# A change to a kernel

A Trainium2 kernel in raw Bass. Each change is traced through the code before it is run; then its result is given, and at the end why.

## The inputs

From the reference program:

~~~python
D_MODEL = 1024
BATCH = 1
SEQ = 512
DEPTH = 1
DA_HEADS = 8
DA_DH = 64
DA_QK = DA_HEADS * 2 * DA_DH
DA_V = DA_HEADS * 2 * DA_DH
DA_QBLOCK = 128
ROPE_THETA = 10000.0
GDN_HEADS = 8
GDN_DK = 128
GDN_DV = 128
GDN_QK = GDN_HEADS * GDN_DK
GDN_VW = GDN_HEADS * GDN_DV
GDN_CONV_DIM = 2 * GDN_QK + GDN_VW
CONV_K = 5
GDN_CHUNK = 64
N_EXPERTS = 16
EXPERT_FF = 2048
CAP_FACTOR = 2
NORM_EPS = 1e-6
IN_WIDTH = 2 * DA_QK + DA_V + GDN_CONV_DIM + GDN_VW + 4 * GDN_HEADS + 2 * D_MODEL
CHUNK = 64
Q_BLOCK = 128
A_HEADS = 4
A_HEAD_DIM = 128
A_WIDTH = A_HEADS * A_HEAD_DIM
A_KV_RANK = 128
IDX_HEADS = 8
IDX_DIM = 64
TOPK_MAX = 256
B_HEADS = 4
B_KEY_DIM = 128
B_VAL_DIM = 128
B_WIDTH = B_HEADS * B_VAL_DIM
B_FORGET = B_HEADS * B_KEY_DIM
D_MIX = A_WIDTH + B_WIDTH
REL_BUCKETS = 32
REL_MAX_DIST = 256
DEEPNORM_ALPHA = (2.0 * DEPTH) ** 0.25
DEEPNORM_BETA = (8.0 * DEPTH) ** -0.25
LN_EPS = 1e-5
RMS_EPS = 1e-6
D_IN_PROJ = int(sum(n for _, n in _SPLITS))
def setup_inputs(seed=0):
    out = dict(first_inputs(seed))
    for name, value in second_inputs(seed + 1).items():
        if name != "x":
            out[name + "_2"] = value
    return out
def setup_inputs(seed=0):
    import zlib
    import numpy as np
    out = dict(_drawn_inputs(seed))
    spreads = {}
    factors = {'gdn_norm_w': 5.323,
     'lambda_q1': 5.717,
     'lambda_k1': 8.0,
     'subln_w': 4.576,
     'norm2_w': 4.173,
     'norm_f_w': 2.734,
     'w_uk_2': 3.175,
     'kv_norm_g_2': 8.0,
     'rel_bias_2': 8.0,
     'lb_logits_2': 4.594,
     'hgrn_norm_g_2': 5.81,
     'ln_b_2': 2.87}
    for name, (base, spread) in spreads.items():
        noise = np.random.default_rng([zlib.crc32(name.encode()), seed]).standard_normal(out[name].shape)
        drawn = base * np.exp(spread * noise) if base else spread * noise
        out[name] = __import__('jax').numpy.asarray(drawn.astype(out[name].dtype))
    for name, factor in factors.items():
        out[name] = (out[name] * factor).astype(out[name].dtype)
    return out
~~~

## The kernel

This version passes the check below. Parts that the changes do not touch are left out, as marked.

~~~python
import math
from contextlib import ExitStack
import numpy as np
import concourse.bass as bass
from concourse import mybir
F32 = mybir.dt.float32
ALU = mybir.AluOpType
ACT = mybir.ActivationFunctionType
AX = mybir.AxisListType.X
P = 128
S = 512
NT = S // P
D = 1024
KD = D // P
HEADS = 8
# ... lines 16 to 69 left out
class Chain:
    def __init__(self, eng, own, counts):
        self.eng, self.own, self.counts = eng, own, counts
    def __call__(self, ins, sem=None, last=True):
# ... lines 74 to 77 left out
        if last:
            self.eng.wait_ge(sem, self.counts[key])
def build(nc, io):
    ctx = ExitStack()
    counts = {}
    with ctx:
        def sb(name, cols):
            return ctx.enter_context(nc.sbuf_tensor(name, [P, cols], F32))
# ... lines 86 to 99 left out
        up = [tab[:, T_UP + n * P:T_UP + (n + 1) * P] for n in range(NL)]
        iota = tab[:, T_IOTA:T_IOTA + CAP]
        X = sb("X", NT * D)
# ... lines 103 to 154 left out
        def load_slab(eng, slot, src, cols):
            k = src.shape[0] // P
            dst = SLB[slot][:, 0:k * cols].rearrange("p (k n) -> p k n", k=k)
            eng.dma_start(dst, src.rearrange("(k p) n -> p k n", p=P)).then_inc(slab_in[slot], 16)
            slab_n[slot] += 16
            return slab_in[slot], slab_n[slot]
        def slab(slot, k=KD, cols=512):
            return SLB[slot][:, 0:k * cols].rearrange("p (k n) -> p k n", k=k)
# ... lines 163 to 184 left out
        LO, HI, KLO, KHI = slice(0, H2), slice(H2, S), slice(0, K2), slice(K2, KD)
# ... lines 186 to 190 left out
        def left_of(src, s1, s2, s3, s4):
            return {M1: src[:, KLO, LO], M2: src[:, KHI, LO], M3: s4, M4: src[:, KHI, HI], M5: s1, M6: s2, M7: s3}
# ... lines 193 to 206 left out
        with nc.Block() as block:
            @block.sync
            def _(sp):
                def tile(t):
                    sp.dma_start(x3[:, t, :], io["x"][0, t * P:(t + 1) * P, :]).then_inc(tile_in[t], 16)
                def weights(i):
                    g = SLABS1[i]
                    src = w_in[:, g * 512:(g + 1) * 512]
                    if i:
                        load_slab(sp, i % 4, src, 512)
                        return
                    src = src.rearrange("(k p) n -> p k n", p=P)
                    sp.dma_start(slab(0)[:, 0:4, :], src[:, 0:4, :]).then_inc(first_half, 16)
                    tile(1)
                    sp.dma_start(slab(0)[:, 4:8, :], src[:, 4:8, :]).then_inc(slab_in[0], 16)
# ... lines 222 to 233 left out
                for name, n in (("norm1_w", 8), ("norm2_w", 8), ("subln_w", 1), ("gdn_norm_w", 1),
                                ("lb_logits_2", 8), ("hgrn_norm_g_2", 4)):
                    src = io[name]
                    src = src.rearrange("l (k p) -> (l k) p", p=P)
                    sp.dma_start(rows[at_row:at_row + n, P:2 * P], src).then_inc(rows_in, 16)
# ... lines 239 to 268 left out
            def _(pe):
# ... lines 270 to 298 left out
                def product(i, p):
# ... lines 300 to 308 left out
                    elif p == M6:
                        pe.wait_ge(st_sum, 2)
                        pe.wait_ge(st_t, 4 * i + 2)
                    elif p == M2:
                        pe.wait_ge(st_act, 2 * i + 1)
                    elif p == M7:
# ... lines 315 to 317 left out
                    elif p == M5:
                        pe.wait_ge(st_act, 2 * i + 2)
                    elif p == M4:
# ... lines 321 to 325 left out
                    for g in range(2):
                        cols = slice(g * P, (g + 1) * P)
                        for k in range(K2):
                            lhs, rhs = (w[:, k, cols], x_[:, k, :]) if i < NST - 1 else (x_[:, k, cols], w[:, k, :])
# ... lines 330 to 340 left out
            def _(act):
                a = A()
                nc.scalar.preload_act_table_set("natural_log_exp_and_others")
                def tile(t):
# ... lines 345 to 348 left out
                    rsqrt(a, stat[:, 8 + t:9 + t], stat[:, t:t + 1], 1.0 / D, tile_rstd)
# ... lines 350 to 477 left out
            def _(pe):
                def scores(n):
# ... lines 480 to 482 left out
                    elif n:
# ... lines 484 to 487 left out
                    for m_ in range(2):
                        rows_ = slice(64 * m_, 64 * m_ + 64)
# ... lines 490 to 640 left out
        inv = {n: sem("w_" + n) for n in ("gram", "kd", "src", "cols", "diff", "exp", "fac", "rows", "kk", "kt")}
        NC3 = 3 * HEADS
        SEQ = [u for i in range(HEADS) for u in (HEADS + i, i, 2 * HEADS + i)]
        POS = {u: p for p, u in enumerate(SEQ)}
# ... lines 645 to 660 left out
        grow = nc.dram_tensor("grow", [P, P], F32, kind="Internal").ap()
        Q32 = [slice(32 * b, 32 * b + 32) for b in range(4)]
# ... lines 663 to 666 left out
        EXTRA = [(kind, j) for kind, order in (("attn", range(KD)), ("gate", range(KD)), ("z", (0, 1, 2, 3, 5, 6, 4, 7))) for j in order]
        cut = [wab_[:, i * P:(i + 1) * P] for i in range(2)]
# ... lines 669 to 671 left out
        with nc.Block() as block:
            @block.gpsimd
            def _(pool):
# ... lines 675 to 683 left out
                for d, own, other in ((0, left, right_), (1, right_, left)):
                    g(gp.tensor_scalar(of_d(own, d), of_d(beta, d), 1.0, None, ALU.mult))
                    g(gp.memset(of_d(other, d), 1.0), inv["src"] if d else None)
# ... lines 687 to 690 left out
                pool.wait_ge(inv["cols"], 2)
# ... lines 692 to 699 left out
            def _(sp):
# ... lines 701 to 714 left out
                for i in range(HEADS):
                    matrix_rows(i)
                    if i == 3:
                        sp.wait_ge(inv["cols"], 2)
                        sp.dma_start(grow, trow).then_inc(inv["rows"], 16)
            @block.tensor
            def _(pe):
# ... lines 722 to 739 left out
                def sums(u):
# ... lines 741 to 745 left out
                    if n == 5:
                        pe.wait_ge(inv["cols"], 2)
                    pe.matmul(PS[4 + n % 2][:, :], ones, sq[n % 2], start=True, stop=True).then_inc(ss3, 1)
                def turn(u):
                    n = AT[u]
                    if u in NTH:
                        pe.wait_ge(qk_norm, NTH[u] + 1)
                        src = gk[:, u - HEADS, :]
                    else:
                        pe.wait_ge(silu_done, POS[u] + 1)
                        src = conv[POS[u] % 3]
# ... lines 757 to 760 left out
                    for t in range(NT):
                        m = pe.transpose(PS[6 + n % 2][:, t * P:(t + 1) * P], src[:, t * P:(t + 1) * P], ident)
# ... lines 763 to 772 left out
                def turn_factors():
                    pe.wait_ge(inv["src"], 1)
                    for a_ in range(3):
                        for r in (slice(0, 64), slice(64, 128)):
# ... lines 777 to 800 left out
            def _(act):
# ... lines 802 to 818 left out
                for p, u in enumerate(SEQ):
# ... lines 820 to 833 left out
                    elif p % 3 == 2:
# ... lines 835 to 838 left out
                        if i == 3:
                            a(cp(tcol, PS[5][:, 128:320], ACT.Copy), inv["cols"])
                            a(cp(trow, PS[5][:, 320:448], ACT.Copy), inv["cols"])
# ... lines 842 to 848 left out
            def _(dve):
                v = V()
                tt, stt = nc.vector.tensor_tensor, nc.vector.scalar_tensor_tensor
                def convolve(p):
# ... lines 853 to 856 left out
                    if p >= 3:
                        if SEQ[p - 3] in NTH:
                            dve.wait_ge(qk_norm, NTH[SEQ[p - 3]] + 1)
                        elif SEQ[p - 3] < HEADS:
# ... lines 861 to 913 left out
        names = ("zero", "lt_ready", "y_ready", "y_out", "upper_read", "x32", "xd_act", "xd_dve", "xop", "x64",
                 "gk_done", "gq_done", "row_read", "diff_ready", "qe_ready", "dec_ready", "ba_ready", "qd_ready", "AT_ready", "qk_ready",
                 "P_done", "P_ready", "XO_done", "XO_ready", "XOT_done", "XOT_ready", "wP_done", "wP_ready", "XX_done", "XL_ready",
                 "ks_done", "bv_ready", "rr_ready", "vn_done", "vn_ready", "vs_ready", "o_done", "s_done",
# ... lines 918 to 950 left out
        BLK = (slice(0, 64), slice(64, 128))
# ... lines 952 to 960 left out
        spent.extend([p3_done, conv_done, silu_done, sq3, ss3, rstd3, qk_norm, tr3, tr3_evac, *pre.values(),
                      *[inv[n] for n in ("gram", "kd", "src", "cols", "diff", "exp", "kk")]])
        with nc.Block() as block:
            @block.sync
            def _(sp):
                def load_piece(m):
                    kind, j = EXTRA[m]
                    if kind == "attn":
                        src = wpa[:, j * P:(j + 1) * P]
                    else:
                        c0 = (GATE_A if kind == "gate" else ZG) + j * P
                        src = w_in[:, c0:c0 + P]
# ... lines 973 to 976 left out
                    sp.dma_start(piece[m % 2], src.rearrange("(k p) n -> p k n", p=P)).then_inc(piece_in[m % 2], 16)
                def rows(n):
                    for q, d, c, heads, B, W in each(n):
# ... lines 980 to 983 left out
                        src = grow[mats(c, d, heads):mats(c, d, heads) + 4, :]
                        sp.dma_start(flat(B["RW"]), src.rearrange("(o h) t -> o (h t)", o=1).to_broadcast([P, 512])).then_inc(row_in[d], 16)
                    for q, d, c, heads, B, W in each(n):
# ... lines 987 to 990 left out
                        src = grow[64 + mats(c, d, heads):68 + mats(c, d, heads), :]
                        sp.dma_start(flat(B["BR"]), src.rearrange("(o h) t -> o (h t)", o=1).to_broadcast([P, 512])).then_inc(brow_in[d], 16)
# ... lines 993 to 1026 left out
            def _(pe):
                def project(m, to, lo=0, hi=KD):
                    if lo == 0:
                        pe.wait_ge(piece_in[m % 2], 16 * (m // 2 + 1))
                    src = oaT if EXTRA[m][0] == "attn" else hT
                    order = (*range(KD // 2, KD), *range(KD // 2)) if m == KD - 1 else range(lo, hi)
                    for k in order:
                        m_ = pe.matmul(to[:, :], piece[m % 2][:, k, :], src[:, k, :], start=(k == order[0] and lo == 0), stop=(k == order[-1] and hi == KD))
# ... lines 1035 to 1041 left out
                def more(n, i):
                    if SHARE[n] == 1 and n < len(PAIRS):
                        filler(EX0[n], *((0, KD // 2), (KD // 2, KD))[i])
                    elif extra(n, i) is not None:
# ... lines 1046 to 1059 left out
                def gram_q(n):
                    for q, d, c, heads, B, W in each(n):
                        if n:
                            pe.wait_ge(E4["qk_ready"], q - 1)
                        for i, h in enumerate(heads):
                            cs = slice(c * P, (c + 1) * P)
# ... lines 1066 to 1114 left out
                def scan_bank_free(n, q):
                    if n == 0:
                        pe.wait_ge(E4["ex_out"], KD)
                    elif goes_on(n - 1):
# ... lines 1119 to 1140 left out
                def scan_o(n):
                    for q, d, c, heads, B, W in each(n):
# ... lines 1143 to 1150 left out
                        m.then_inc(E4["o_done"], 1)
# ... lines 1152 to 1196 left out
            def _(act):
# ... lines 1198 to 1216 left out
                def decays(n):
# ... lines 1218 to 1222 left out
                    for q, d, c, heads, B, W in each(n):
                        act.wait_ge(E4["o_done"], q - 3)
                        a(cp(W["QD"], B["RW"], ACT.Exp), E4["dec_ready"])
                def diagonal(n):
                    for q, d, c, heads, B, W in each(n):
                        if d:
# ... lines 1229 to 1231 left out
                            elif n >= 2:
# ... lines 1233 to 1317 left out
            def _(dve):
# ... lines 1319 to 1333 left out
                def outputs(n):
                    for q, d, c, heads, B, W in each(n):
                        o = ogT[:, heads[0]:heads[0] + 4, c * P:(c + 1) * P]
                        dve.wait_ge(E4["o_done"], q + 1)
# ... lines 1338 to 1373 left out
                def diagonal(n):
                    for q, d, c, heads, B, W in each(n):
# ... lines 1376 to 1385 left out
                        elif n >= 2:
# ... lines 1387 to 1409 left out
                v(tt(EL, KT, EL, ALU.mult), E4["lt_ready"])
                for j in range(31):
                    ni, nj = 31 - j, j + 1
                    t_ = sub[:, 0:2 * ni * nj].rearrange("p (b i c) -> p b i c", b=2, i=ni)
                    v(tt(t_, Lv[:, j, :, nj:32].unsqueeze(3).to_broadcast([P, 2, ni, nj]),
                         Yv[:, :, j, 0:nj].unsqueeze(2).to_broadcast([P, 2, ni, nj]), ALU.mult))
                    v(tt(Yv[:, :, nj:32, 0:nj], Yv[:, :, nj:32, 0:nj], t_, ALU.subtract), E4["y_ready"] if j + 2 in FINAL else None)
                exponents(0)
                products(0)
                diagonal(0)
                filled(KD)
                for n in range(len(PAIRS) + 1):
                    now, scan, ahead = n < len(PAIRS), n >= 1, n + 1 < len(PAIRS)
                    if scan:
                        right(n - 1)
                    if now:
                        joined(n)
                    more(n, 0)
                    if now:
                        joined_T(n)
                    if scan:
                        outputs(n - 1)
                    if ahead:
                        exponents(n + 1)
                    if now:
                        corner(n)
                    if scan and goes_on(n - 1):
                        states(n - 1)
                    if ahead:
                        products(n + 1)
                        diagonal(n + 1)
                    more(n, 1)
            gate5, merge5, m5, out5 = [sem(n) for n in ("gate5", "merge5", "m5", "out5")]
            q_sum, q_wt, q_t, q_done, q_act, q_dve = [sem(n) for n in ("q_sum", "q_wt", "q_t", "q_done", "q_act", "q_dve")]
            wpg, wo = io["w_proj_gdn"][0], io["w_out"][0]
            w5 = [(7, (slab_in[7], slab_n[7]))]
            sg = SL[2][:, :].rearrange("p (k s) -> p k s", k=KD)
            nt = SL[0][:, :].rearrange("p (k s) -> p k s", k=KD)
            NQ = 4
            SLOT5 = (7, 5, 6, 4)
            sum5 = [[quarter(reg, i) for i in range(4)] for reg in (X, HT)]
            wsum5 = [[quarter(reg, at_ + i) for i in range(2)] for reg, at_ in ((SL[1], 0), (SL[1], 2), (R[5], 0), (R[5], 0))]
            ORDER5 = [(M1, M2, M6, M7, M5, M4, M3)] + [tuple(range(SEVEN))] * (NQ - 1)
            def done5(i, p):
                return SEVEN * i + ORDER5[i].index(p) + 1
            gate_pr = R[5][:, 2048:4096].rearrange("p (u s) -> p u s", u=4)
            def turned_left(src, s1, s2, s3, s4):
                return {M1: src[:, KLO, HI], M2: src[:, KHI, HI], M3: s4, M4: src[:, KHI, LO], M5: s1, M6: s2, M7: s3}
            left5 = [left_of(hT, *sum5[0]), turned_left(ogT, *sum5[1])]
            def tokens5(i, row):
                return (LO, HI)[row if i < 2 else 1 - row]
            def dest5(i, row, col):
                dst = sg[:, 4 * i:4 * i + 4, :] if i < 2 else gate_pr
                return dst[:, 2 * col:2 * col + 2, tokens5(i, row)]
            EVICT5 = (("11", "sixth", "seventh", "22", "21", "12"), ("sixth", "seventh", "22", "21", "12"),
                      ("sixth", "11", "seventh", "22", "21", "12"), ("sixth", "11", "seventh", "22", "21", "12"))
            def dve5(i, what):
                return sum(len(e) for e in EVICT5[:i]) + EVICT5[i].index(what) + 1
            def act5(i, what):
                return i + 1 + (i > 1 or what == "11")
            n2row = R[4][:, 3072:4096]
            h2 = R[5][:, :].rearrange("p (t d) -> p t d", t=NT)
            Sel = [R[4][:, 2048 + i * 512:2560 + i * 512].rearrange("p (t n) -> p t n", t=NT) for i in range(2)]
            NPAIR = NE // 2
            XC = [R[4][:, i * 1024:(i + 1) * 1024].rearrange("p (k n) -> p k n", k=KD) for i in range(2)]
            junk2 = R[4][:, 2048:3072]
            affT, mx8 = R[4][0:NE, 2048:2560], R[4][0:NE, 2560:2568]
            posT = R[4][0:NE, 3072:3584]
            STc = R[4][:, 3072:3584].rearrange("p (t n) -> p t n", t=NT)
            SelW = R[4][:, 3584:4096].rearrange("p (t n) -> p t n", t=NT)
            SG = [HT[:, 0:512], HT[:, 512:1024]]
            H = HT[:, 1024:2048].rearrange("p (j n) -> p j n", j=2)
            HTE = HT[:, 2048:3072].rearrange("p (c n) -> p c n", c=8)
            YP = HT[:, 3072:4096]
            wr = wab_[:, 0:KD * NE].rearrange("p (k e) -> p k e", k=KD)
            lg, posm = sa, G
# ... lines 1486 to 1492 stand in the diff
            NR = len(RING)
            PER = 12
            DOWN = (0, 2, 1, 3)
            ring_in = [sem(f"ring_in{i}") for i in range(NR)]
            first_bank = lambda c: PS[(4, 5, 6, 7, 2, 3, 4, 5)[c]][:, 0:P]
            GB, UB, TB, DB, OB = (PS[0], PS[1]), (PS[2], PS[3]), PS[4], PS[5], (PS[6], PS[7])
            w2 = io["w_in_2"][0]
            PROJ2 = [("b_f", B_F), ("b_q", B_Q), ("a_iq", A_IQ), ("b_i", B_I), ("a_q", A_Q), ("a_gate", A_GATE), ("b_gate", B_GATE)]
            MISC = P + 64 + 8
            wm = R[3][:, 0:KD * MISC].rearrange("p (k n) -> p k n", k=KD)
            nfrow = R[1][:, 0:D]
            consts_in = sem("consts_in")
            w_uk = tab[:, T_LE:T_LE + 512].rearrange("p (h r) -> p h r", h=4)
            onehot = R[1][0:32, 2560:2560 + REL]
            rb = R[1][0:32, 3200:3204]
            kvrow = stat128
            def load2(eng, i):
                name, c0 = PROJ2[i]
                load_slab(eng, i % 2, w2[:, c0:c0 + 512], 512)
                after2[i] = slab_n[i % 2]
            after2 = {}
            quarter_in = []
            def free_ring(eng, buf):
                eng.wait_ge(E7["used"], max(r for r in range(NE * PER) if RING[r % NR] is buf) + 1)
            def expert_slab(eng, r):
                x, part = r // PER, r % PER
                if part < 8:
                    w, rows, f0 = (w_gate, w_up)[part // 4], 256, part % 4 * 256
# ... lines 1521 to 1532 stand in the diff
                for k in range(4):
                    eng.dma_start(RING[r % NR][:, k * D:(k + 1) * D], src[:, k * D:(k + 1) * D]).then_inc(slab_in[4 + k], 16)
                    slab_n[4 + k] += 16
                    quarter_in.append((slab_in[4 + k], slab_n[4 + k]))
            spent.extend([inv["fac"], inv["rows"], inv["kt"], *piece_in, first_done, *row_in, *brow_in,
                          *[E4[n] for n in E4 if n not in ("qq4", "sq4", "ss4", "rstd4", "og_ready")]])
            @block.sync
            def _(sp):
                halves = lambda src, n: src[:, n * 512:(n + 1) * 512]
                sp.wait_ge(E4["o_done"], 2 * len(PAIRS))
                sp.dma_start(wr, io["w_router"][0].rearrange("(k p) e -> p k e", p=P)).then_inc(E6["wr"], 16)
                for slot, src in ((5, halves(w_in[:, GATE_G:GATE_G + D], 1)), (6, halves(wpg, 0)), (4, halves(wpg, 1)),
                                  (0, halves(wo, 0)), (1, halves(wo, 1))):
                    if slot == 4:
                        sp.wait_ge(E4["sq4"], HEADS)
                    elif slot == 0:
                        sp.wait_ge(E4["og_ready"], HEADS)
                    elif slot == 1:
                        sp.wait_ge(q_done, 2 * SEVEN)
                    w5.append((slot, load_slab(sp, slot, src, 512)))
                sp.dma_start(x3, io["x"][0].rearrange("(t p) d -> p t d", p=P)).then_inc(x_in, 16)
                for r in range(NE * PER):
                    if r == 0:
                        sp.wait_ge(q_done, NQ * SEVEN)
                    elif r == 2:
                        sp.dma_start(n2row, io["norm2_w"].to_broadcast([P, D])).then_inc(E6["n2"], 16)
                    elif r == 4:
                        sp.wait_ge(merge5, KD)
                    elif r == 5:
                        sp.wait_ge(m5, 2 * NT)
                    elif r >= NR + 4:
                        sp.wait_ge(E7["used"], r - NR + 1)
                    expert_slab(sp, r)
                free_ring(sp, R[1])
                sp.dma_start(nfrow, io["norm_f_w"].unsqueeze(0).to_broadcast([P, D])).then_inc(consts_in, 16)
                sp.dma_start(onehot, io["table"][0:32, T_BUCKET:T_BUCKET + REL]).then_inc(consts_in, 16)
                sp.dma_start(rb, io["rel_bias_2"]).then_inc(consts_in, 16)
                sp.dma_start(kvrow, io["kv_norm_g_2"].to_broadcast([P, P])).then_inc(consts_in, 16)
                sp.dma_start(w_uk, io["w_uk_2"][0].rearrange("h d r -> d h r")).then_inc(consts_in, 16)
                free_ring(sp, R[3])
                for to, c, n in ((0, A_CKV, P), (P, A_IK, 64), (P + 64, A_IW, 8)):
                    sp.dma_start(wm[:, :, to:to + n], w2[:, c:c + n].rearrange("(k p) n -> p k n", p=P)).then_inc(consts_in, 16)
            @block.gpsimd
            def _(pool):
                g = G_()
                sub = nc.gpsimd.tensor_tensor
                for i in (2, 3):
                    slot, (sm, val) = w5[i]
                    w = slab(slot)
                    t1_, t2_ = wsum5[i]
                    pool.wait_ge(sm, val)
                    if i == 3:
                        pool.wait_ge(q_done, done5(2, M5))
                    else:
                        pool.wait_ge(E4["og_ready"], HEADS)
                    g(sub(t1_, w[:, KLO, HI], w[:, KLO, LO], ALU.subtract), q_t)
                    g(sub(t2_, w[:, KHI, HI], t1_, ALU.subtract), q_t)
                    g(sub(w[:, KLO, HI], w[:, KHI, HI], w[:, KLO, HI], ALU.subtract), q_t)
                    pool.wait_ge(q_done, done5(i, M1))
                    g(sub(w[:, KLO, LO], w[:, KHI, LO], t2_, ALU.subtract), q_t)
                clear_spent(pool)
                g(nc.gpsimd.memset(gl[:, 63:64], 0.0))
                clean.append((pool_link, counts[id(pool_link)]))
            @block.tensor
            def _(pe):
                def sums(h):
                    pe.wait_ge(E4["sq4"], h + 1)
                    if h >= 4:
                        pe.wait_ge(E4["rstd4"], h - 3)
                    pe.matmul(PS[4 + h % 4][:, :], ones, nt[:, h, :], start=True, stop=True).then_inc(E4["ss4"], 1)
                def product(i, p):
                    slot, (sm, val) = w5[i]
                    x_, w = left5[i // 2][p], right_of(slab(slot), *wsum5[i])[p]
                    aside = i == 0 and p == M2
                    bank_ = bank2(PS[2 if aside else 2 * (i % 2) + p % 2][:, :])
                    sums_, wsum, wsums_ = 4 * (i // 2), (q_wt, q_t)[i // 2], 4 * (i % 2)
                    if p == M1:
                        pe.wait_ge(sm, val)
                        if i == 0:
                            pe.wait_ge(E4["XL_ready"], 2 * len(PAIRS))
                        if i == 1:
                            pe.wait_ge(q_dve, dve5(0, "11"))
                        if i >= 2:
                            pe.wait_ge(q_dve, dve5(i - 2, "12"))
                            pe.wait_ge(E4["og_ready"], HEADS)
                    elif p == M6:
                        pe.wait_ge(q_sum, sums_ + 2)
                        pe.wait_ge(wsum, wsums_ + 2)
                    elif p == M2:
                        if not aside:
                            pe.wait_ge(q_act, act5(i, "one"))
                    elif p == M7:
                        pe.wait_ge(q_sum, sums_ + 3)
                        pe.wait_ge(wsum, wsums_ + 3)
                        pe.wait_ge(q_dve, dve5(i, "sixth"))
                    elif p == M5:
                        if i == 0:
                            pe.wait_ge(q_act, act5(i, "one"))
                        elif i == 1:
                            pe.wait_ge(q_act, act5(i, "11"))
                        else:
                            pe.wait_ge(q_dve, dve5(i, "11"))
                    elif p == M4:
                        pe.wait_ge(wsum, wsums_ + 4)
                        pe.wait_ge(q_dve, dve5(i, "seventh"))
                    else:
                        pe.wait_ge(q_sum, sums_ + 4)
                        pe.wait_ge(q_dve, dve5(i, "22"))
                    for g in range(2):
                        for k in range(K2):
                            m = pe.matmul(bank_[:, g, :], w[:, k, g * P:(g + 1) * P], x_[:, k, :], start=((aside or p in OPENS) and g == k == 0),
                                          stop=(k == K2 - 1), skip_group_check=True)
                    m.then_inc(q_done, 1)
                for i in range(NQ):
                    for p in ORDER5[i]:
                        product(i, p)
                        if (i, p) == (0, M2):
                            pe.wait_ge(E4["ex_dve"], len(EXTRA) - KD)
                            pe.wait_ge(E4["o_ready"], 2 * len(PAIRS))
                        if i == 0 and p in (M2, M6, M7, M5):
                            h = 2 * (M2, M6, M7, M5).index(p)
                            sums(h)
                            sums(h + 1)
                def out_proj(u):
                    t, n = u // 2, u % 2
                    slot, (sm, val) = w5[4 + n]
                    if t == 0:
                        pe.wait_ge(sm, val)
                    pe.wait_ge(merge5, KD - 1 if u < 2 else KD)
                    if u >= 4:
                        pe.wait_ge(out5, u - 3)
                    for k in range(KD):
                        m = pe.matmul(PS[u % 4][:, :], mT[:, k, t * P:(t + 1) * P], slab(slot)[:, k, :],
                                      start=(k == 0), stop=(k == KD - 1))
                    m.then_inc(m5, 1)
                def turn_x(t):
                    pe.wait_ge(out5, 2 * t + 2)
                    for hf in range(2):
                        if t:
                            pe.wait_ge((E6["low"], E6["t_evac"])[hf], t)
                        else:
                            pe.wait_ge(merge5, KD)
                        for k in range(4):
                            m = pe.transpose(PS[4 + hf][:, k * P:(k + 1) * P], x3[:, t, (4 * hf + k) * P:(4 * hf + k + 1) * P], ident)
                        m.then_inc(E6["t_done"], 1)
                def logits(t):
                    if t == 0:
                        pe.wait_ge(E6["wrn"], 1)
                    pe.wait_ge(E6["low"], t + 1)
                    pe.wait_ge(E6["t_evac"], t + 1)
                    for k in range(KD):
                        m = pe.matmul(PS[6][:, t * NE:(t + 1) * NE], hT[:, k, t * P:(t + 1) * P], wr[:, k, :],
                                      start=(k == 0), stop=(k == KD - 1))
                    m.then_inc(E6["lg_done"], 1)
                for t in range(NT):
                    out_proj(2 * t)
                    if t:
                        turn_x(t - 1)
                    out_proj(2 * t + 1)
                    if t:
                        logits(t - 1)
                turn_x(NT - 1)
                logits(NT - 1)
                pe.wait_ge(*clean[0])
                pe.wait_ge(E6["aff"], 1)
                for t in range(NT):
                    m = pe.transpose(PS[7][0:NE, t * P:(t + 1) * P], aff3[:, t, :], ident)
                m.then_inc(E6["affT"], 1)
                pe.wait_ge(E6["late"], 1)
                warm_up(pe, WARM_ROUTER, PS[0][:, 0:P])
                pe.wait_ge(E6["keep"], 1)
                for t in range(NT):
                    m = pe.transpose(PS[4][:, t * NE:(t + 1) * NE], posT[:, t * P:(t + 1) * P], ident[0:NE, 0:NE])
                m.then_inc(E6["pos"], 1)
                def first_gather(j, k):
                    pe.wait_ge(E6["sel"], 1)
                    for t in range(NT):
                        m = pe.matmul(first_bank(2 * j + k), h2[:, t, 256 * j + k:256 * (j + 1):2],
                                      Sel[0][:, t, :], start=(t == 0), stop=(t == NT - 1))
                    m.then_inc(E7["xg"], 1)
                def gather(q, hf):
                    pe.wait_ge(E6["sel"], q + 1)
                    for c in range(4):
                        j, k = (4 * hf + c) // 2, c % 2
                        for t in range(NT):
                            m = pe.matmul(OB[hf][:, c * P:(c + 1) * P], h2[:, t, 256 * j + k:256 * (j + 1):2],
                                          Sel[q % 2][:, t, :], start=(t == 0), stop=(t == NT - 1))
                    m.then_inc(E7["xg"], 1)
                def arrive(x, part):
                    r = x * PER + part
                    halves_ = 1 if r >= NR and r % NR < 4 else 0
                    pe.wait_ge(ring_in[r % NR], 16 * (r // NR + 1 + halves_))
                    return RING[r % NR][:, :]
                def wide(banks, x, part):
                    toks = slice(x % 2 * CAP, (x % 2 + 1) * CAP)
                    for j in range(4):
                        opening = x == 0 and part == 0
                        if opening and j == 0:
                            first_gather(0, 0)
                        w = arrive(x, part + j).rearrange("p (k n) -> p k n", k=2)
                        for k in range(2):
                            first, last = j == 0 and k == 0, j == 3 and k == 1
                            if opening:
                                if not last:
                                    first_gather(j + k, 1 - k)
                                pe.wait_ge(E7["xc"], 2 * j + k + 1)
                            for n in range(2):
# ... lines 1740 to 1747 stand in the diff
                    for c in range(4):
                        m = pe.transpose(TB[:, c * P:(c + 1) * P], H[:, j, c:512:4], ident)
                    m.then_inc(E7["tp_done"], 1)
                def down(x, n):
                    quarters = x == NE - 1 and n == 3
                    if quarters:
                        r = x * PER + 8 + n
                        w = RING[r % NR][:, :].rearrange("p (k n) -> p k n", k=4)
                    else:
                        w = arrive(x, 8 + n).rearrange("p (k n) -> p k n", k=4)
                    if n % 2 == 0:
                        pe.wait_ge(E7["tp_evac"], 2 * x + n // 2 + 1)
                    if n == 0 and x:
                        pe.wait_ge(E7["y"], x)
                    half, c0 = DOWN[n] // 2, DOWN[n] % 2 * 4
                    for k in range(4):
                        hk = HTE[:, c0 + k, half * CAP:(half + 1) * CAP]
                        first, last = n == 0 and k == 0, n == 3 and k == 3
                        if quarters:
                            pe.wait_ge(*quarter_in[k])
                        pe.matmul(DB[0:CAP, :], hk, w[:, k, 0:512], start=first, stop=last)
                        m = pe.matmul(DB[CAP:P, :], hk, w[:, k, 512:1024], start=first, stop=last)
                    m.then_inc(E7["used"], 1)
                for q in range(NPAIR):
                    if q:
                        pe.wait_ge(E7["xc"], 2 * q + 8)
                    for e in range(2):
                        x = 2 * q + e
                        wide(GB, x, 0)
                        if e == 1:
                            pe.wait_ge(E7["selw"], q + 1)
                            if q + 1 < NPAIR:
                                pe.wait_ge(E7["xc"], 2 * q + 9)
                            for t in range(NT):
                                m = pe.transpose(OB[0][:, t * P:(t + 1) * P], SelW[:, t, :], ident)
                            m.then_inc(E7["st"], 1)
                        wide(UB, x, 4)
                        if q + 1 < NPAIR:
                            if q:
                                pe.wait_ge(E7["o_free"], 8 * q)
                            gather(q + 1, e)
                        turn(x, 0)
                        down(x, 0)
                        down(x, 1)
                        turn(x, 1)
                        down(x, 2)
                        down(x, 3)
                    if q == NPAIR - 1:
                        break
                    pe.wait_ge(E7["y"], 2 * q + 2)
                    pe.wait_ge(E7["stc"], q + 1)
                    if q + 1 < NPAIR:
                        pe.wait_ge(E7["xc"], 2 * q + 10)
                    for n in range(2 * NT):
                        t, half = n // 2, n % 2
                        if n >= 2:
                            pe.wait_ge(E7["o_free"], 8 * q + n - 1)
                        pe.matmul(OB[half][:, :], STc[:, t, :], YP[:, half * 512:(half + 1) * 512], start=True, stop=True)\
                          .then_inc(E7["o_done"], 1)
            @block.scalar
            def _(act):
                a = A()
                nc.scalar.preload_act_table_set("natural_log_exp_and_others")
                def norm(h):
                    act.wait_ge(E4["ss4"], h + 1)
                    rsqrt(a, nt[:, h, :], PS[4 + h % 4][:, :], 1.0 / P, E4["rstd4"], 0, LN_QK)
                def square(h):
                    a(nc.scalar.activation(nt[:, h, :], ogT[:, h, :], ACT.Square))
                    a(nc.scalar.activation(gq[:, h, :], gq[:, h, :], ACT.Square, scale=math.sqrt(EPS) * P), E4["qq4"])
                def first(i):
                    act.wait_ge(q_done, done5(i, M1))
                    if i == NQ - 1:
                        act.wait_ge(merge5, 3)
                    a(nc.scalar.activation(dest5(i, 1, 0), bank2(PS[2 * (i % 2)][:, :]), ACT.Copy), q_act)
                def corner(i):
                    act.wait_ge(q_done, done5(i, M2))
                    a(nc.scalar.activation(dest5(i, 0, 0), bank2(PS[2 * (i % 2)][:, :]), ACT.Copy), q_act)
                def tanh(i):
                    act.wait_ge(q_dve, dve5(i, "12"))
                    half = sg[:, 4 * i:4 * i + 4, :]
                    a(nc.scalar.activation(half, half, ACT.Tanh, scale=0.5), gate5)
# ... lines 1829 to 1844 left out
                for t in range(NT):
# ... lines 1846 to 1850 left out
                    rsqrt(a, stat[:, 8 + t:9 + t], stat[:, t:t + 1], 1.0 / D, E6["rstd"])
# ... lines 1852 to 1855 left out
                def gathered(q, hf):
                    act.wait_ge(E7["xg"], 2 * q + hf + 7)
                    nc.scalar.activation(XC[q % 2][:, 4 * hf:4 * hf + 4, :], OB[hf][:, :].rearrange("p (k n) -> p k n", k=4),
                                         ACT.Copy).then_inc(E7["xc"], 1)
                for c in range(KD):
                    act.wait_ge(E7["xg"], c + 1)
                    nc.scalar.activation(XC[0][:, c, :], first_bank(c), ACT.Copy).then_inc(E7["xc"], 1)
                for x in range(NE):
                    for j in range(2):
                        act.wait_ge(E7["used"], PER * x + 4)
                        nc.scalar.activation(SG[j], GB[j][:, :], ACT.Silu).then_inc(E7["silu"], 1)
                    if x // 2 + 1 < NPAIR:
                        gathered(x // 2 + 1, x % 2)
                    for j in range(2):
                        act.wait_ge(E7["tp_done"], 2 * x + j + 1)
                        nc.scalar.activation(HTE[:, 4 * j:4 * j + 4, :], TB[:, :].rearrange("p (c n) -> p c n", c=4), ACT.Copy)\
                          .then_inc(E7["tp_evac"], 1)
                nc.scalar.preload_act_table_set("natural_log_exp_and_others")
            @block.vector
            def _(dve):
# ... lines 1876 to 1913 left out
                def merge(i, row, col):
                    units = slice(4 * (i - 2) + 2 * col, 4 * (i - 2) + 2 * col + 2)
# ... lines 1916 to 2019 left out
                for q in range(NPAIR):
                    if 1 <= q < NPAIR - 1:
                        dve.wait_ge(E7["xg"], 2 * q + 6)
                        select(q + 1)
                    for e in range(2):
                        x = 2 * q + e
                        for j in range(2):
                            dve.wait_ge(E7["used"], PER * x + 8)
                            dve.wait_ge(E7["silu"], 2 * x + j + 1)
                            tt(H[:, j, :], SG[j], UB[j][:, :], ALU.mult).then_inc(E7["h"], 1)
                            if e == 0 and j == 1:
                                tt(SelW.rearrange("p t (e c) -> p t e c", e=2), sel_of(q), of_pair(aff3, q), ALU.mult).then_inc(E7["selw"], 1)
                        dve.wait_ge(E7["used"], PER * x + 12)
                        rows = slice(e * CAP, (e + 1) * CAP)
                        nc.vector.tensor_copy(YP[rows, 0:512], DB[0:CAP, :])
                        nc.vector.tensor_copy(YP[rows, 512:1024], DB[CAP:P, :]).then_inc(E7["y"], 1)
                        if e == 0:
                            dve.wait_ge(E7["st"], q + 1)
                            nc.vector.tensor_copy(STc, OB[0][:, :].rearrange("p (t n) -> p t n", t=NT)).then_inc(E7["stc"], 1)
                    if q == NPAIR - 1:
                        break
                    for n in range(2 * NT):
                        t, half = n // 2, n % 2
                        xs = x3[:, t, half * 512:(half + 1) * 512]
                        dve.wait_ge(E7["o_done"], 8 * q + n + 1)
                        tt(xs, xs, OB[half][:, :], ALU.add).then_inc(E7["o_free"], 1)
            E8 = {n: sem("f_" + n) for n in ("o_done", "add", "rstd", "x", "t_done", "t_evac", "high", "misc", "free")}
# ... lines 2047 to 2096 left out
            E10 = {n: sem("i_" + n) for n in ("dot", "relu", "used", "f", "fr", "row", "out", "in")}
# ... lines 2098 to 2120 left out
            junk = R[5][:, 0:D]
# ... lines 2122 to 2125 left out
            spent.extend([gate5, merge5, m5, out5, q_sum, q_wt, q_t, q_done, q_act, q_dve, *E6.values(), *E7.values(), *ring_in,
# ... lines 2127 to 2157 left out
            def _(pool):
                g = G_()
                pool.wait_ge(E7["used"], NE * PER)
# ... lines 2161 to 2187 left out
            def _(pe):
                def last_pair(t):
                    if t == 3:
                        pe.wait_ge(E8["add"], 2)
                    for half in range(2):
                        pe.matmul(pair(t)[half][:, :], STc[:, t, :], YP[:, half * 512:(half + 1) * 512], start=True, stop=True)\
                          .then_inc(E8["o_done"], 1)
# ... lines 2195 to 2212 left out
                pe.wait_ge(E7["stc"], NPAIR)
                pe.wait_ge(E7["tp_evac"], 2 * NE)
# ... lines 2215 to 2230 left out
                def index_dots(n):
# ... lines 2232 to 2240 left out
                    for half in range(2):
                        r = slice(64 * half, 64 * half + 64)
                        m = pe.matmul(PS[6 + half][:, 0:W], iqT[r, h // 2, t * P:(t + 1) * P], ik2[r, 0:W], start=True, stop=True)
# ... lines 2244 to 2314 left out
                def q_lat(h):
                    if h == 0:
                        pe.wait_ge(E9["evac"], UNIT["a_q", 3] + 1 - FIRST)
                    elif h == 1:
# ... lines 2319 to 2342 left out
                def product(i, p):
# ... lines 2344 to 2348 left out
                    elif p == M6:
# ... lines 2350 to 2353 left out
                    elif p == M2:
                        pe.wait_ge(z_act, 2 * i + 1)
                    elif p == M7:
# ... lines 2357 to 2359 left out
                    elif p == M5:
                        pe.wait_ge(z_act, 2 * i + 2)
                    elif p == M4:
# ... lines 2363 to 2396 left out
            def _(act):
                a = A()
                def tile(t):
                    act.wait_ge(E8["add"], 2 * t + 2)
                    a(nc.scalar.activation(junk, x3[:, t, :], ACT.Square, accum_out=stat[:, t:t + 1]))
                    rsqrt(a, stat[:, 8 + t:9 + t], stat[:, t:t + 1], 1.0 / D, E8["rstd"])
# ... lines 2403 to 2477 left out
                for n in range(FIRST, len(UNITS)):
# ... lines 2479 to 2485 left out
                    elif name == "b_i":
# ... lines 2487 to 2513 left out
                    for m in dots_after(n):
                        W = (ITEMS[m][0] + 1) * P
                        act.wait_ge(E10["dot"], m + 1)
                        if 2 <= m < 8:
                            act.wait_ge(E10["used"], m - 1)
                        elif m >= 8:
                            act.wait_ge(E10["used"], max(8, m - 3))
# ... lines 2521 to 2533 left out
            def _(dve):
                v = V()
                tt, ts, stt = nc.vector.tensor_tensor, nc.vector.tensor_scalar, nc.vector.scalar_tensor_tensor
                def add_pair(t):
                    for half in range(2):
                        xs = x3[:, t, half * 512:(half + 1) * 512]
                        dve.wait_ge(E8["o_done"], 2 * t + half + 1)
                        v(tt(xs, xs, pair(t)[half][:, :], ALU.add), E8["add"])
# ... lines 2542 to 2544 left out
                dve.wait_ge(E7["o_free"], 2 * NT * (NPAIR - 1))
# ... lines 2546 to 2649 left out
                def weigh(n):
# ... lines 2651 to 2655 left out
                    if h == 0:
                        v(ts(sc, rel(n)[:, 0:W], w, None, ALU.mult), E10["used"])
                    else:
                        v(stt(sc, rel(n)[:, 0:W], w, sc, ALU.mult, ALU.add), E10["used"])
# ... lines 2660 to 2681 left out
                for i in range(1, NL + 1):
                    if i == 2:
                        evict(2, "21")
                    elif i == 3:
# ... lines 2686 to 2715 left out
                        sem_ = E12["S"] if h == 3 else None
# ... lines 2717 to 2744 left out
        lgrow, lbrow = R[4][:, 0:D], R[4][:, D:2 * D]
        sqr, fin = R[1][:, 0:D], R[1][:, D:2 * D]
        E11 = {n: sem("j_" + n) for n in ("s", "lm", "exp", "p", "t", "te", "o", "oe", "v", "g")}
        E13 = {n: sem("l_" + n) for n in ("og", "rows", "y", "x", "sum", "nm", "var", "out", "st")}
        NU2 = 4 * NT
        TILES = [3, 2, 1, 0]
        PV, UP, Y = PS[4], PS[5], PS[6:8]
        with nc.Block() as block:
            @block.sync
            def _(sp):
                sp.dma_start(lgrow, io["ln_g_2"].to_broadcast([P, D])).then_inc(E13["rows"], 16)
                sp.dma_start(lbrow, io["ln_b_2"].to_broadcast([P, D])).then_inc(E13["rows"], 16)
                for n in range(2 * NT):
                    t, half = TILES[n // 2], n % 2
                    cols = slice(half * 512, (half + 1) * 512)
                    sp.wait_ge(E13["out"], n + 1)
                    sp.dma_start(io["out"][0, t * P:(t + 1) * P, cols], x3[:, t, cols]).then_inc(E13["st"], 16)
                sp.wait_ge(E13["st"], 16 * 2 * NT)
# ... lines 2763 to 2836 left out
            def _(act):
# ... lines 2838 to 2857 left out
                def spread(i):
# ... lines 2859 to 2861 left out
                    rsqrt(a, s[:, 4:5], s[:, 3:4], 1.0 / D, E13["var"], eps=LN_EPS)
# ... lines 2863 to 2884 left out
            def _(dve):
# ... lines 2886 to 2899 left out
                def out(i):
                    tok = slice(TILES[i] * P, (TILES[i] + 1) * P)
# ... lines 2902 to 2907 left out
                def centre(i):
# ... lines 2909 to 2912 left out
                    v(ts(s[:, 2:3], s[:, 0:1], s[:, 1:2], -1.0 / D, ALU.add, ALU.mult), E13["nm"])
                    v(stt(fin, x3[:, TILES[i], :], s[:, 2:3], lgrow, ALU.add, ALU.mult))
                def finish(i):
                    s = gg[:, 8 * i:8 * i + 8]
                    dve.wait_ge(E13["var"], i + 1)
                    for n in range(2):
                        cols = slice(n * 512, (n + 1) * 512)
                        v(stt(x3[:, TILES[i], cols], fin[:, cols], s[:, 4:5], lbrow[:, cols], ALU.mult, ALU.add), E13["out"])
# ... lines 2921 to 2948 left out
def kernel(**inputs):
# ... lines 2950 to 2954 left out
    io = {name: nc.dram_tensor(name, a.shape, mybir.dt.from_np(a.dtype), kind="ExternalInput").ap()
          for name, a in arrays.items()}
    io["scratch"] = nc.dram_tensor("scratch", [4, P * REL], F32, kind="Internal").ap()
    io["out"] = nc.dram_tensor("y", [1, S, D], F32, kind="ExternalOutput").ap()
# ... lines 2959 to 2961 left out
~~~

## The check

Each version is built for the chip and then run in the instruction-level simulator with its race detector on. The run must end, and the outputs must be finite and agree with the reference within bounds. A version can fail by a data race, a semaphore race, a deadlock, NaN or inf, wrong values, a read of memory that it has not written, or a refusal by the build. The simulator fills memory that was never written with NaN and refuses most reads of bytes that still belong to an earlier tile.

## Change 1, to the kernel above

~~~diff
--- before.py
+++ after.py
@@ -1486,7 +1486,7 @@
             lg3, aff3, posm3 = (ap.rearrange("p (t e) -> p t e", t=NT) for ap in (lg, aff, posm))
             names = ("late", "n2", "wr", "rstd", "low", "t_done", "t_evac", "lg_done", "lgm", "exp", "aff", "affT", "wrn", "keep", "pos", "sel")
             E6 = {n: sem("r_" + n) for n in names}
-            names = ("xg", "xc", "selw", "st", "stc", "used", "half", "silu", "h", "tp_done", "tp_evac", "y", "o_done", "o_free")
+            names = ("xg", "xc", "selw", "st", "stc", "used", "silu", "h", "tp_done", "tp_evac", "y", "o_done", "o_free")
             E7 = {n: sem("e_" + n) for n in names}
             w_gate, w_up, w_down = io["w_gate"][0], io["w_up"][0], io["w_down"][0]
             RING = [R[1], R[2], R[3], SL[3], SL[2], SL[0], SL[1], R[6]]
@@ -1521,12 +1521,6 @@
                 else:
                     w, rows, f0 = w_down, 512, DOWN[part - 8] * 512
                 src = w[x, f0:f0 + rows, :].rearrange("(p k) n -> p (k n)", p=P)
-                if NR <= r < NR + 4:
-                    for k in range(2):
-                        eng.wait_ge(*((E7["used"], r - NR + 1) if k else (E7["half"], r - NR + 1)))
-                        cols = slice(k * 2 * D, (k + 1) * 2 * D)
-                        eng.dma_start(RING[r % NR][:, cols], src[:, cols]).then_inc(ring_in[r % NR], 16)
-                    return
                 if r < NE * PER - 1:
                     eng.dma_start(RING[r % NR][:, :], src).then_inc(ring_in[r % NR], 16)
                     return
@@ -1740,8 +1734,6 @@
                                 for half in range(2):
                                     m = pe.matmul(banks[n][half * CAP:(half + 1) * CAP, :], XC[x // 2 % 2][:, 2 * j + k, toks],
                                                   w[:, k, (2 * half + n) * 512:(2 * half + n + 1) * 512], start=first, stop=last)
-                            if opening and k == 0:
-                                m.then_inc(E7["half"], 1)
                         m.then_inc(E7["used"], 1)
                 def turn(x, j):
                     pe.wait_ge(E7["h"], 2 * x + j + 1)
~~~

### Trace

1. The diff, in order.
 - Hunk 1 drops "half" from the `E7` names, so one semaphore goes.
 - Hunk 2 drops the branch in `expert_slab` for `NR <= r < NR + 4`: two waits per slab (`E7["half"]`, `E7["used"]`) and two half-slab DMAs with two `ring_in` increments. The buffers are `RING[0..3]` = R[1], R[2], R[3], SL[3].
 - Hunk 3 drops the `m.then_inc(E7["half"], 1)` of the opening matmuls in `wide`.

2. Name check. The printed users of `E7["half"]` were the removed wait and the removed increment. `free_ring`, `down`, the scalar block and the vector block name other keys. `spent.extend([... *E7.values() ...])` iterates, so it adapts. The printed text leaves no dangling key.

3. Increment attachment. In `wide`, each j still ends with `m.then_inc(E7["used"], 1)`, on the last matmul of k = 1. For x = 0, part 0, that makes `used` 1, 2, 3, 4 after slabs 0 to 3. Removing the `half` increment does not alter these counts.

4. Loader, first trips. `RING` has eight entries, so NR = 8. The `sp` loop waits as follows: r = 0 on `q_done` 28; r = 4 on `merge5`, KD; r = 5 on `m5`, 2*NT = 8; `elif r >= NR + 4` starts at r = 12 with `used` >= 5. At r = 2 a DMA is issued and nothing is waited on. Trips 6 to 11 match no branch.

5. Question: what now holds r = 8 until slab 0 has been used? Formerly the removed branch waited for `half` >= 1 before the first half and for `used` >= 1 before the second. Now r = 8 falls through to `if r < NE * PER - 1` (8 < 191) and runs `eng.dma_start(RING[r % NR][:, :], src).then_inc(ring_in[r % NR], 16)` at once. The destination is the whole of R[1].

6. Could the r = 5 wait cover it? `m5` reaching 8 means that the out projections are finished. The PE program reads RING[0] much later, in `wide(GB, 0, 0)`, after `turn_x(NT - 1)`, `logits`, the `affT`, `keep` and `pos` steps and `first_gather`, which waits for `E6["sel"]`. No `m5` value implies that read, so the DMA of r = 8 is not ordered after the matmuls on slab 0.

7. Write against write. The r = 0 DMA and the r = 8 DMA are both issued by `sp`, with no wait on `ring_in[0]` between them. The `merge5` wait does not imply the completion of slab 0's load: PE first waits on `ring_in[0]` in `arrive(0, 0)`. The Trainium skill's DMA page states that DMAs on the same engine or queue are not ordered in their writes, and that the completion semaphore must be waited on. The writes of r = 2 and r = 10 on R[3], both issued by `sp` with no wait on `ring_in[2]` between them, therefore overlap with nothing ordering them. The same holds for r = 11 on SL[3].

8. Read against write. `arrive(0, 0)` waits for `ring_in[0]` >= 16*(0 + 1 + 0) = 16. The DMA of r = 8 may land before, during or after the matmuls `w[:, k, ...]` on R[1]. Slab 8 is `w_down` data, so the gate product could read the wrong weights. On `ring_in[2]` the count of 16 can also be filled by a mix of the increments of r = 2 and r = 10, a secondary semaphore hazard at PE's wait.

9. Counts on the reading side. `halves_ = 1 if r >= NR and r % NR < 4 else 0` is unchanged. For r = 8 the wait is 16*(1 + 1 + 1) = 48. Issued so far on `ring_in[0]`: 16 for r = 0 and 16 for r = 8, total 32. The next increment is from r = 16, which `sp` issues only after `used` >= 9, and `used` reaches 9 only after `down(0, 0)`, itself behind `arrive(0, 8)`. The cycle closes: PE waits for 48, `sp` waits for 9, so the run would hang there on every schedule if it came that far.

10. Middle and last trips. For r = 12, `halves_` is 0 and the wait on `ring_in[4]` is 32, met by r = 4 and r = 12. Trip r = 191 has r % 8 = 7 and uses `quarter_in`, untouched by the change. The mismatch is confined to ring entries 0 to 3.

11. Ranking. The DMA of r = 8 is issued right after slabs 6 and 7, once `m5` is 8, while the router is still ahead. Its write conflicts with PE's reads in the first expert. The mixed count at `arrive(0, 2)` comes later than the second write, and the certain deadlock at `arrive(0, 8)` later still, after eight slabs have been used. No order exists for the pair on R[1] on any schedule (the write of r = 8 against PE's reads), so the race detector should meet that unordered access first; the forecast is a data race, with the deadlock behind it.

Verdict before the run: it fails with a data race (chance of passing: 2 in 100).

### Result

The version failed with a data race.

~~~text
RaceCondition: Single-core race (core 0)
WRITE(R3) without proper synchronization with prior op WRITE(R3) that updates ring_in2 to 16, but this WRITE only waited on ring_in2 >= 0. Both are SDMA packets (numbered per (queue, engine) ring, over the whole run, in the order their producers registered them): prior is packets on HWDGE queue of SP (qSPDynamicHW) engines 0,1,2,3,4,5,6,7,8,9,10,11,12,13,14,15 (#160 on engine 0); current is packets on HWDGE queue of SP (qSPDynamicHW) engines 0,1,2,3,4,5,6,7,8,9,10,11,12,13,14,15 (#168 on engine 0): same ring (engine 0), but no packet from #160 up to (not including) #168 carries DMB or WB, and  [cut]
Prior Instruction I-6755 :  SP DMACopy out=[dt.float32@R3_set:[[4096, 128], [1, 4096]]] in=[dt.float32@w_gate_set+1048576:[[4096, 128], [1, 4096]]] queue=qSPDynamicHW mode=Copy oob_is_err=True cce_op=AluOpType.bypass single_packet=False ant_dge_precooked=True  update:S[ring_in2]+=16
Current Instruction I-6765 :  SP DMACopy out=[dt.float32@R3_set:[[4096, 128], [1, 4096]]] in=[dt.float32@w_down_set+524288:[[4096, 128], [1, 4096]]] queue=qSPDynamicHW mode=Copy oob_is_err=True cce_op=AluOpType.bypass single_packet=False ant_dge_precooked=True  update:S[ring_in2]+=16
~~~

## Trying a fix

Step 7 found it: the message's prior write on R3 is trip 2, its current write trip 10, waiting only for `ring_in2` >= 0; the message is cut. Trips 8 to 11 need the wait on `used`. Step 9's count of 48 needs mending too, since each slab now adds 16.

~~~diff
--- before.py
+++ after.py
@@ -1555,5 +1555,5 @@
                     elif r == 5:
                         sp.wait_ge(m5, 2 * NT)
-                    elif r >= NR + 4:
+                    elif r >= NR:
                         sp.wait_ge(E7["used"], r - NR + 1)
                     expert_slab(sp, r)
@@ -1715,6 +1715,5 @@
                 def arrive(x, part):
                     r = x * PER + part
-                    halves_ = 1 if r >= NR and r % NR < 4 else 0
-                    pe.wait_ge(ring_in[r % NR], 16 * (r // NR + 1 + halves_))
+                    pe.wait_ge(ring_in[r % NR], 16 * (r // NR + 1))
                     return RING[r % NR][:, :]
                 def wide(banks, x, part):
~~~

Trip 10 now waits for `used` >= 3, which follows PE's wait for 16 on `ring_in[2]` and its matmuls on that slab; trips 8, 9 and 11 are alike. PE's count for r = 8 falls to 32, which two whole loads supply. No cycle appears, because `used` 1 to 4 need only slabs 0 to 3. The remaining risk is a count in a left-out line that still expects the extra 16, which seems unlikely. Chance of passing: 95 in 100.

The patched version passed the check.

The pass bears out the forecast: the race is gone and no hang took its place. The patch cures the fault: slabs 8 to 11 stay whole loads, now held until PE has used their buffers. It gives up no part of the change. The wait could equally stand in `expert_slab`, where the deleted branch was. Neither hunk was tested alone, so the hang on 48 follows from the printed counts alone, and the patched version was not run on a chip.

## Why change 1 failed

The rule comes from the skill's DMA page: writes on the same queue are not ordered without the completion semaphore. Before the change, the waits on `half` and `used` supplied that order, since both counts rise only after PE's wait on `ring_in`. A chip would be harmed as well: the `w_down` data can overwrite gate weights before PE reads them, and by the code's counts PE and `sp` would then wait for each other (not run).

The trace in hindsight. The forecast of a data race was right. Steps 4, 5 and 7 decided it, and step 7 already lists the reported pair. Step 11 is false in "the race detector should meet that unordered access first", said of R[1]: the message names R3. Why R3 came before R1 is not shown. `sp` issues the `n2row` load between trips 1 and 2, and the waits on its semaphore are in left-out lines. So the two writes on R[1], and those on R[2], were ordered: trips 8 and 9 were issued before trip 10 and not reported, and step 11's "No order exists for the pair on R[1] on any schedule" holds only for the write of r = 8 against PE's reads. The counts in step 9 recompute correctly, but the hang was not run. The patched version has neither fault. The results do not settle step 8's wrong weights.

To carry over. When a special case that holds its own waits and split increments is removed from a ring loader, check that each reuse of a slot is still ordered after the slot's earlier load and its last reads, and recount the consumer's semaphore target for the increments now made.
